# A change to a kernel

A Trainium2 kernel in raw Bass. Each change is traced through the code before it is run; then its result is given, and at the end why.

## The inputs

From the reference program:

~~~python
D_MODEL = 1024
BATCH = 1
SEQ = 512
DEPTH = 2
MIX_WIDTH = D_MODEL
POOL_WIDTH = MIX_WIDTH // 4
POOL_WINDOWS = (2, 4, 8, 16)
POOL_GROUPS = len(POOL_WINDOWS)
POOL_GROUP_DIM = POOL_WIDTH // POOL_GROUPS
HEAD_DIM = 64
ATTN_WIDTH = MIX_WIDTH - POOL_WIDTH
N_HEADS = ATTN_WIDTH // HEAD_DIM
DILATED_PATTERNS = ((128, 1), (512, 4), (2048, 16))
ROPE_THETA = 500000.0
ROPE_DIM = HEAD_DIM // 4
D_FF = 2816
IN_PROJ_WIDTH = POOL_WIDTH + 3 * ATTN_WIDTH
NORM_EPS = 1e-6
MASK_VALUE = -1e30
DEPTH_2 = 1
D_MIX = D_MODEL
D_A = D_MIX // 2
D_B = D_MIX - D_A
H_A = D_A // HEAD_DIM
H_B = D_B // HEAD_DIM
N_KV = 2
GQA = H_B // N_KV
D_KV = N_KV * HEAD_DIM
CHUNK = 128
CMP_BLOCK = 32
CMP_STRIDE = 16
CMP_HIDDEN = 256
SEL_BLOCK = 64
N_SELECT = 16
WINDOW = 512
Q_BLOCK = 128
N_GATES = 3
D_IN = 2 * D_A + D_B + 6 * D_KV + N_GATES * H_B
D_FF_2 = int(math.ceil(8 * D_MODEL / 3 / 256)) * 256
EPS = 1e-6
NEG = -1e30
FORCE = 1e4
_first_inputs = second_inputs
def setup_inputs(seed=0):
    out = dict(first_inputs(seed))
    for name, value in second_inputs(seed + 1).items():
        if name != "x":
            out[name + "_2"] = value
    return out
def setup_inputs(seed=0):
    import zlib
    import numpy as np
    out = dict(_drawn_inputs(seed))
    spreads = {}
    factors = {}
    for name, (base, spread) in spreads.items():
        noise = np.random.default_rng([zlib.crc32(name.encode()), seed]).standard_normal(out[name].shape)
        drawn = base * np.exp(spread * noise) if base else spread * noise
        out[name] = __import__('jax').numpy.asarray(drawn.astype(out[name].dtype))
    for name, factor in factors.items():
        out[name] = (out[name] * factor).astype(out[name].dtype)
    return out
~~~

## The kernel

This version passes the check below. Parts that the changes do not touch are left out, as marked.

~~~python
from contextlib import ExitStack
import numpy as np
import concourse.bass as bass
from concourse import mybir
F32 = mybir.dt.float32
F32R = mybir.dt.float32r
I32 = mybir.dt.int32
ALU = mybir.AluOpType
ACT = mybir.ActivationFunctionType
P = 128
T = 512
D = 1024
KT = D // P
DEPTH = 2
DFF = 2816
FT = DFF // P
NQ = T // P
HD = 64
EPS = 1e-6
SCALE = HD ** -0.5
NEG = -1e30
POOL_W = 256
PAIRS = 6
WINDOWS = (2, 4, 8, 16)
PAD = 8
POOL_OPS = 2 + 10
STEPS = PAIRS * 8
# ... lines 28 to 33 stand in the diff
NGATE = 24
SLABS = 16
U_FFN = 3 * FT
U_PROJ = 2 + 3 * PAIRS
U_OUT = KT
U_LAYER = 2 * U_FFN + U_PROJ + U_OUT
U_PROJ2 = 18
U_BLOCK2 = DEPTH * U_LAYER
U_ALL = U_BLOCK2 + U_PROJ2 + U_OUT + U_FFN
ORDER2 = [12, 13, 14, 8, 15, 16, 17, 9, 4, 5, 6, 10, 7, 0, 1, 2, 3, 11]
HEAD_ORDER = np.r_[0:8, 16:40, 8:16, 40:64]
ROPE_READS = 5
def down_bank(m):
    return 4 + m % 4
TILES2 = (3, 0, 2, 1)
STEPS2 = 64
FILL2 = 8 * (2,) + 4 * (3, 2, 3, 2, 3, 2, 2, 2) + (3, 3, 2, 2, 2) + 19 * (0,)
OUT_BANK = (0, 1, 2, 5, 3, 4, 7, 6)
Q_UNIT = (3, 7, 11, 17)
GV_UNIT = (8, 9, 10, 12)
GU_UNIT = (13, 14, 15, 16)
EVACUATED = {2: 1, 3: 2, 0: 3, 4: 4, 1: 5, **{n: n + 1 for n in range(5, U_PROJ2)}}
SHARED = ["gate_sums", "values0", "gate_turn", "hidden0", "values1", "hidden_turn0", "rows0", "keys", "hidden1",
          "hidden_turn1", "block_values", "rows1", "scores0", "weights0", "blocks0", "rows2", "blocks1",
          "gated0", "gated1", "gated2", "gated3", "rows3", "spatial0", "spatial1", "spatial2", "spatial3",
          "rows4", "scores1", "rows5", "weights1", "blocks2", "rows6", "blocks3", "rows7", "sums", "norm_rows"]
def written(name):
    return SHARED.index(name) + 1
def read_before(name):
    return SHARED.index(name)
def read_after(name):
    return SHARED.index(name) + 1
def shape_constants():
    p = np.arange(P)[:, None]
# ... lines 68 to 90 left out
def build(nc, d):
    ctx = ExitStack()
    with ctx:
        def sem(name):
            return ctx.enter_context(nc.semaphore(name))
        def sb(name, shape, dt=F32, at=ctx):
            return at.enter_context(nc.sbuf_tensor(name, shape, dt))
        xh = sb("xh", [P, KT, T], F32R)
# ... lines 99 to 101 left out
        wh = sb("wh", [P, 2, 8, P], F32R)
        wl = sb("wl", [P, 2, 8, P], F32R)
# ... lines 104 to 111 left out
        poolscale = sb("poolscale", [P, DEPTH, 2])
# ... lines 113 to 118 left out
        poolw = sb("poolw", [P, DEPTH, 2, HD], at=block1)
# ... lines 120 to 123 left out
        mh1 = sb("mh1", [P, KT, T], F32R, at=mix1)
        ml1 = sb("ml1", [P, KT, T], F32R, at=mix1)
# ... lines 126 to 128 left out
        ks = sb("ks", [P, 2, 2, T], F32R, at=mix1)
# ... lines 130 to 217 left out
        B = [ctx.enter_context(nc.psum_tensor(f"bank{i}", [P, T], F32)) for i in range(8)]
# ... lines 219 to 235 left out
        hi_split = sem("hi_split")
        split_done = sem("split_done")
        unit_used = sem("unit_used")
# ... lines 239 to 245 left out
        both_means = sem("both_means")
        root_done = sem("root_done")
        rstd_done = sem("rstd_done")
        gain12_set = sem("gain12_set")
        gu_evac = sem("gu_evac")
        silu_done = sem("silu_done")
        act_part = sem("act_part")
        act_done = sem("act_done")
        acc_done = sem("acc_done")
        trig = sem("trig")
        trig_act = sem("trig_act")
        tables_done = sem("tables_done")
        pool_step = sem("pool_step")
        pool_evac = sem("pool_evac")
        proj_read = sem("proj_read")
        qk_hi = sem("qk_hi")
        qk_lo = sem("qk_lo")
        v_evac = sem("v_evac")
        rope_a = sem("rope_a")
        rope_done = sem("rope_done")
        vt_done = sem("vt_done")
        vtok_done = sem("vtok_done")
        s_done = sem("s_done")
        dve_turn = sem("dve_turn")
        t_done = sem("t_done")
        exp_done = sem("exp_done")
        rec_done = sem("rec_done")
        rb_done = sem("rb_done")
        num_done = sem("num_done")
        on_done = sem("on_done")
        zeroed = sem("zeroed")
        ot_done = sem("ot_done")
        tr_done = sem("tr_done")
        pte_done = sem("pte_done")
# ... lines 280 to 286 stand in the diff
        half2 = sem("half2")
        gelu_done = sem("gelu_done")
        mean2 = sem("mean2")
        root2 = sem("root2")
        ss2_done = sem("ss2_done")
        rstd2_done = sem("rstd2_done")
        rs_part = sem("rs_part")
        rows_done = sem("rows_done")
        res_part = sem("res_part")
        wg_part = sem("wg_part")
        wg_done = sem("wg_done")
        hb_done = sem("hb_done")
        gate_b = sem("gate_b")
        gates_done = sem("gates_done")
        shift_done = sem("shift_done")
        blk_done = sem("blk_done")
        hid_mm = sem("hid_mm")
        k2_hi = sem("k2_hi")
        k2_low = sem("k2_low")
        q2_hi = sem("q2_hi")
        q2_low = sem("q2_low")
        s2_done = sem("s2_done")
        t2_done = sem("t2_done")
        exp2_done = sem("exp2_done")
        tr2_done = sem("tr2_done")
        pte2_done = sem("pte2_done")
        pv2_done = sem("pv2_done")
        num2_done = sem("num2_done")
        o2_add = sem("o2_add")
        rec2_part = sem("rec2_part")
        rec2_done = sem("rec2_done")
        rb2_done = sem("rb2_done")
        shared_written = sem("shared_written")
        shared_read = sem("shared_read")
# ... lines 321 to 349 left out
        def _(sp):
            def load_pair(pair, e, first):
                if not first:
                    sp.wait_ge(split_done, pair * 2 - 2)
# ... lines 354 to 390 left out
        def _(pool):
            E = PAD + T + PAD
            low, high = slice(0, HD), slice(HD, P)
            inner = slice(PAD, PAD + T)
            add, mul, sub = ALU.add, ALU.mult, ALU.subtract
            pool_ops = [
# ... lines 397 to 399 left out
                (win[high, 1, inner], win[high, 0, PAD - 1:PAD + T - 1],
                 win[high, 0, PAD + 1:PAD + T + 1], add),
                (win[high, 0, inner], win[high, 1, inner], invcount[high, 0, :], mul),
# ... lines 403 to 405 left out
                (win16[high, inner], win[high, 1, PAD - 4:PAD + T - 4],
                 win[high, 1, PAD + 4:PAD + T + 4], add),
                (win[low, 1, inner], win[low, 1, inner], invcount[low, 1, :], mul),
                (win[high, 1, inner], win16[high, inner], invcount[high, 1, :], mul),
                (padded[:, :, inner], win[:, :, inner], padded[:, :, inner], sub),
            ]
            def pool_op(l, n, u):
# ... lines 413 to 416 left out
                pool.wait_ge(split_done, u + 1)
# ... lines 418 to 420 left out
            def split_units(i, beside=lambda n, u: None):
                for e in range(2):
                    for h in range(2):
# ... lines 424 to 426 left out
                        pool.wait_ge(unit_used, u + 1)
                        nc.gpsimd.nop().then_inc(split_begun, 1)
                        src = raw[:, e, h, :].rearrange("p (k n) -> p k n", k=8)
                        nc.gpsimd.tensor_scalar(wh[:, h, :, :], src, 1.0, 1.0, ALU.mult, ALU.mult)\
                            .then_inc(hi_split, 1)
                        pool.wait_ge(hi_split, u + 1)
                        nc.gpsimd.tensor_tensor(wl[:, h, :, :], src, wh[:, h, :, :].bitcast(F32),
                                                ALU.subtract).then_inc(split_done, 1)
                        beside(2 * e + h, u)
            with pool.Fori(0, DEPTH) as l:
                with pool.Fori(0, U_FFN // 4 + 1) as i:
                    split_units(l * (U_LAYER // 4) + i)
                nc.gpsimd.memset(kl[:, :, :, :].bitcast(F32), 0.0).then_inc(zeroed, 1)
                nc.gpsimd.memset(padded[:, :, :], 0.0).then_inc(zeroed, 1)
                nc.gpsimd.memset(win[:, :, :], 0.0).then_inc(zeroed, 1)
                split_units(l * (U_LAYER // 4) + (U_FFN // 4 + 1))
                split_units(l * (U_LAYER // 4) + (U_FFN // 4 + 2), lambda n, u: pool_op(l, n - 1, u) if n else None)
                for group in range(2):
                    split_units(l * (U_LAYER // 4) + (U_FFN // 4 + 3 + group), lambda n, u: pool_op(l, 4 * group + n + 3, u)
                                if 4 * group + n + 3 < len(pool_ops) else None)
                with pool.Fori(U_FFN // 4 + 5, U_LAYER // 4) as i:
                    split_units(l * (U_LAYER // 4) + i)
            with pool.Fori(U_BLOCK2 // 4, U_ALL // 4) as i:
                split_units(i)
        @block.tensor
        def _(pe):
            pe.nop().then_inc(unit_used, 2)
            pe.nop().then_inc(tr_done, 3)
            pe.nop().then_inc(pv_done, 2)
            def split_product(bank, slot, k, rh, rl, start, stop):
                mm = nc.tensor.matmul(bank, wh[:, slot, k, :], rh, start=start, stop=False)
                mm = nc.tensor.matmul(bank, wh[:, slot, k, :], rl, start=False, stop=False)
                return nc.tensor.matmul(bank, wl[:, slot, k, :], rh, start=False, stop=stop)
            def sum_of_sums(prep, bank, sums=rstd):
                pe.wait_ge(ones_in, 16)
                pe.wait_ge(sq_used, prep * 8 + 12)
# ... lines 463 to 471 stand in the diff
                        mm = nc.tensor.matmul(banks[e][:, :], wh[:, e, k, :], xl[:, k, :], start=False,
                                              stop=(k == KT - 1))
                    mm.then_inc(unit_used, 1)
# ... lines 475 to 488 stand in the diff
                    if k == 0:
                        pe.wait_ge(split_done, u + 1)
                    mm = split_product(bank[:, :], slot, k, hi[:, k, :], lo[:, k, :], k == 0, k == KT - 1)
                if ks[-1] == KT - 1:
                    mm.then_inc(unit_used, 1)
            def feed_forward(n, prep, ready, u0):
                first_units(ready, u0, B[0:2], lambda: sum_of_sums(prep, B[7]))
                unit_blocks(u0 + 2, 0, B[2], range(KT))
                unit_blocks(u0 + 3, 1, B[3], range(KT))
                with pe.Fori(1, FT // 2) as i:
                    for j in range(4):
                        pe.wait_ge(gu_evac, i * 4 + (n * 2 * FT + (j - 3)))
                        unit_blocks(i * 4 + (u0 + j), j % 2, B[j], range(KT))
                for m in range(KT):
                    if m >= 4:
                        pe.wait_ge(x_done, (ready + 1) * 8 + (m - 3))
                    for f in range(FT):
                        unit, k = divmod(m * FT + f, KT)
                        if m == 0:
                            pe.wait_ge(act_done, f + 1 + n * FT)
                        if k == 0:
                            pe.wait_ge(split_done, unit + 1 + (u0 + 2 * FT))
                        mm = split_product(B[down_bank(m)][:, :], unit % 2, k, acth[:, f, :], actl[:, f, :],
                                           f == 0, f == FT - 1)
                        if k == KT - 1:
                            mm.then_inc(unit_used, 1)
                        elif f == FT - 1:
                            mm.then_inc(acc_done, 1)
            def mixer1(l):
                u0 = l * U_LAYER + U_FFN
                first_units(l * 3 + 1, u0, B[0:2], lambda: sum_of_sums(l * 3 + 1, B[7]))
                unit_blocks(u0 + 2, 0, B[6], range(KT))
                for n, bank in ((3, B[3]), (4, B[4])):
                    unit_blocks(u0 + n, n % 2, bank, range(KT))
                def fill(j, work, count):
                    slot = (1 + j) % 2
                    for n, k in [work.pop(0) for _ in range(count)]:
                        if k == 0:
                            pe.wait_ge(proj_read, l * U_PROJ + (2 if j == 0 and n < 2 else j * 3 + (4 + n)))
                        unit_blocks(u0 + (5 + j * 3 + n), (slot + n) % 2, B[(slot + n) % 2], [k])
                def scores(g):
# ... lines 530 to 535 left out
                    nc.tensor.matmul(o[:, :], qs[:, e, a, i:i + P], ks[:, e, a, :], start=True, stop=False)
                    nc.tensor.matmul(o[:, :], qs[:, e, a, i:i + P], kl[:, e, a, :], start=False, stop=True)\
                        .then_inc(s_done, 1)
                def value_turn(j):
                    pe.wait_ge(v_evac, l * PAIRS + (j + 1))
                    pe.wait_ge(on_done, l * PAIRS + (j + 1))
                    for kt in range(NQ):
                        tr = nc.tensor.transpose(B[6][:, kt * P:(kt + 1) * P], vraw[:, kt * P:(kt + 1) * P], ident[:, :])
                    tr.then_inc(vt_done, 1)
                def turn(g):
                    pe.wait_ge(exp_done, l * STEPS + (g + 1))
                    pe.wait_ge(pte_done, l * STEPS + (g + 1))
                    for kt in range(NQ):
                        tr = nc.tensor.transpose(B[(3, 4)[g % 2]][:, kt * P:(kt + 1) * P],
                                                 sc[:, g % 3, kt * P:(kt + 1) * P], ident[:, :])
                    tr.then_inc(tr_done, 1)
                def values(h):
                    j, half = h // 2, h % 2
                    if half == 0:
                        pe.wait_ge(vtok_done, l * PAIRS + (j + 1))
                        pe.wait_ge(num_done, l * PAIRS + (j + 1))
                    pe.wait_ge(pte_done, l * STEPS + (4 * h + 6))
                    q = 2 * P * half
                    for kt in range(NQ):
                        for a in range(2):
                            r = slice(HD * a, HD * (a + 1))
                            mm = nc.tensor.matmul(B[7][r, q:q + 2 * P], vtok[:, j % 2, kt, r], turned(h)[:, 4 * a + kt, :],
                                                  start=(kt == 0), stop=(kt == NQ - 1))
                    mm.then_inc(pv_done, 1)
                def reciprocal_rows(j):
                    pe.wait_ge(rb_done, l * PAIRS + (j + 1))
                    pe.wait_ge(vtok_done, l * PAIRS + min(j + 2, PAIRS))
                    for i in range(NQ):
                        tr = nc.tensor.transpose(B[6][:, i * P:(i + 1) * P],
                                                 recb[:, 2 * i:2 * i + 2, :].rearrange("p h d -> p (h d)"), ident[:, :])
                    tr.then_inc(ot_done, 1)
# ... lines 572 to 591 stand in the diff
                            pe.wait_ge(proj_read, l * U_PROJ + 5)
                        if g >= 2:
                            turn(g - 2)
                        if s == 2 and j > 0:
                            values(2 * j - 1)
                        if s == 3 and j > 0:
# ... lines 598 to 620 stand in the diff
                feed_forward(l * 2 + 1, l * 3 + 2, l * 3 + 2, l * U_LAYER + (U_FFN + U_PROJ + U_OUT))
            u0 = U_BLOCK2
            def both_sums():
                sum_of_sums(7, B[5])
                sum_of_sums(7, B[6], cos)
            first_units(6, u0, B[0:2], both_sums)
            for n in range(2, 5):
                unit_blocks(u0 + n, n % 2, B[n], range(KT))
            shared = B[6]
            def claim(name):
                pe.wait_ge(shared_read, read_before(name))
            def gate_sums():
                pe.wait_ge(both_means, 2)
                pe.wait_ge(wg_done, 1)
                for k in range(KT):
                    o = shared[0:NGATE, :]
                    nc.tensor.matmul(o, wgh[:, k, :], xh[:, k, :], start=(k == 0), stop=False)
                    nc.tensor.matmul(o, wgh[:, k, :], xl[:, k, :], start=False, stop=False)
                    mm = nc.tensor.matmul(o, wgl[:, k, :], xh[:, k, :], start=False, stop=(k == KT - 1))
                mm.then_inc(shared_written, 1)
            def gate_turn():
                pe.wait_ge(gate_b, 1)
                claim("gate_turn")
                for i in range(NQ):
                    tr = nc.tensor.transpose(shared[:, NGATE * i:NGATE * (i + 1)], graw[0:NGATE, i * P:(i + 1) * P],
                                             ident[0:NGATE, 0:NGATE])
                tr.then_inc(shared_written, 1)
            def value_turn2(c):
                pe.wait_ge(evac2, EVACUATED[(4, 6)[c]])
                claim(f"values{c}")
                for kt in range(NQ):
                    tr = nc.tensor.transpose(shared[:, kt * P:(kt + 1) * P], vs2[:, kt * P:(kt + 1) * P], ident[:, :])
                tr.then_inc(shared_written, 1)
            def hidden(which):
# ... lines 655 to 657 left out
                for s in range(SLABS):
                    mm = nc.tensor.matmul(shared[0:NKV * NCMP, 0:CH], blk[:, which, s, :], w1[:, s, :],
                                          start=(s == 0), stop=(s == SLABS - 1))
                mm.then_inc(shared_written, 1)
                pe.wait_ge(shared_written, written(f"hidden{which}"))
                pe.nop().then_inc(hid_mm, 1)
# ... lines 664 to 669 left out
            def compressed_keys():
                claim("keys")
                for m in range(2):
                    mm = nc.tensor.matmul(shared[:, 0:NKV * NCMP], w2k[:, m, :], hid[:, m, :],
                                          start=(m == 0), stop=(m == 1))
                mm.then_inc(shared_written, 1)
            def compressed_values():
                claim("block_values")
                for kv in range(NKV):
                    for m in range(2):
                        mm = nc.tensor.matmul(shared[0:NCMP, HD * kv:HD * (kv + 1)],
                                              hid[:, m, NCMP * kv:NCMP * (kv + 1)], w2v[:, m, :],
                                              start=(m == 0), stop=(m == 1))
                mm.then_inc(shared_written, 1)
            def compressed_scores(g):
# ... lines 685 to 687 left out
                for hh in range(4):
                    slot, a = (2 * g + hh // 2) % 3, hh % 2
                    for i in range(NQ):
                        o = shared[:, P * i + 32 * hh:P * i + 32 * hh + 32]
                        nc.tensor.matmul(o, qs2[:, slot, a, i * P:(i + 1) * P], kch[:, g, :], start=True, stop=False)
                        mm = nc.tensor.matmul(o, qs2[:, slot, a, i * P:(i + 1) * P], kcl[:, g, :], start=False, stop=True)
                mm.then_inc(shared_written, 1)
            def compressed_turn(g):
                pe.wait_ge(cp_done, g + 1)
                claim(f"weights{g}")
# ... lines 698 to 701 left out
            def compressed_output(pair):
                pe.wait_ge(vz_part, 4)
                claim(f"blocks{pair}")
                for a in range(2):
                    mm = nc.tensor.matmul(shared[HD * a:HD * a + HD, :], vcz[:, pair // 2, 2 * (pair % 2) + a, :], ptc[:, :],
                                          start=True, stop=True)
                mm.then_inc(shared_written, 1)
# ... lines 709 to 714 left out
            def spatial(t):
# ... lines 716 to 718 left out
                for h in range(2):
                    for c in range(NQ):
                        mm = nc.tensor.matmul(shared[HD * h:HD * (h + 1), c * P:(c + 1) * P],
                                              gvtok[:, c, P * t + HD * h:P * t + HD * (h + 1)], wst[:, 2 * t + h, :],
                                              start=True, stop=True)
                mm.then_inc(shared_written, 1)
# ... lines 725 to 747 left out
            def values2(w):
# ... lines 749 to 756 left out
                for kt in range(i + 1):
                    for a in range(2):
                        mm = nc.tensor.matmul(B[7][HD * a:HD * (a + 1), i * P:(i + 1) * P], vall[:, v % 2, kt, kv:kv + HD],
                                              pt2[:, a, kt * P:(kt + 1) * P], start=(kt == 0), stop=(kt == i))
                mm.then_inc(pv2_done, 1)
# ... lines 762 to 769 left out
            def fill2(count):
                for n, k in [work2.pop(0) for _ in range(count)]:
                    if k == 0:
                        pe.wait_ge(evac2, EVACUATED[n - 2 if n >= 7 else n - 5])
                    unit_blocks(u0 + n, n % 2, B[(n - 5) % 2], [k])
            def token_sums(n, bank, src, start, stop):
                for i in range(NQ):
                    mm = nc.tensor.matmul(bank[:, i:i + 1], src[:, i * P:(i + 1) * P], ones[:, 0:1], start=start, stop=stop)
                return mm
# ... lines 779 to 782 left out
            def out_half(unit, js):
                uo = u0 + U_PROJ2
                for j in js:
# ... lines 786 to 788 left out
                    if j == 0:
                        pe.wait_ge(split_done, uo + unit + 1)
                    pe.wait_ge(ml2_done, k + 1)
                    mm = split_product(B[OUT_BANK[m]][:, :], unit % 2, j, mh2[:, k, :], ml2[:, k, :], k == 0, k == KT - 1)
                    if j == 7:
                        mm.then_inc(unit_used, 1)
                    elif k == KT - 1:
                        mm.then_inc(acc2_done, 1)
# ... lines 797 to 859 left out
            for i in range(NQ):
# ... lines 861 to 864 left out
                mm = nc.tensor.matmul(o, vs2[:, i * P:(i + 1) * P], ones[:, 0:1], start=False, stop=True)
            mm.then_inc(shared_written, 1)
# ... lines 867 to 877 left out
            feed_forward(4, 8, 8, u0 + (U_PROJ2 + U_OUT))
            sum_of_sums(9, B[0])
        @block.scalar
        def _(act):
            act.dma_start(gains[:, :, :, :], d["gains"]).then_inc(gains_in, 16)
            act.dma_start(ones[:, :], d["c_ones"]).then_inc(ones_in, 16)
            act.nop().then_inc(pte_done, 2)
            act.nop().then_inc(num_done, 1)
            act.nop().then_inc(pte2_done, 2)
# ... lines 887 to 895 left out
            def scaled_parts(prep, gains_of):
                for m in range(KT):
                    act.wait_ge(x_done, prep * 8 + (m + 1))
                    nc.scalar.activation(xh[:, m, :], x[:, m, :], ACT.Identity, scale=gains_of(m))\
# ... lines 900 to 911 left out
            def high_k(pair, e, a):
                act.wait_ge(rope_done, pair * 2 + 2)
                for b in (a, 1 - a):
                    nc.scalar.activation(ks[HD * b:HD * (b + 1), e, a, :], qk[HD * a:HD * (a + 1), 1, :], ACT.Copy)\
                        .then_inc(qk_hi, 1)
            def mixer1(l):
# ... lines 918 to 922 left out
                    act.wait_ge(tr_done, l * STEPS + (g + 4))
                    act.wait_ge(pv_done, l * HALVES + (h + 1))
                    nc.scalar.activation(turned(h)[:, 4 * a:4 * a + 4, P * i:P * (i + 1)],
                                         B[(3, 4)[g % 2]][:, :].rearrange("p (k n) -> p k n", k=NQ), ACT.Copy)\
                        .then_inc(pte_done, 1)
                def spread_reciprocals(j):
                    act.wait_ge(rec_done, l * PAIRS + (j + 1))
                    nc.scalar.activation(recb[:, :, :], srec[:, :].rearrange("p (c a) -> p c a", a=1)
                                         .to_broadcast([P, 8, HD]), ACT.Copy).then_inc(rb_done, 1)
                def numerators(j):
                    act.wait_ge(pv_done, l * HALVES + (2 * j + 4))
                    nc.scalar.activation(on[:, :], B[7][:, :], ACT.Copy).then_inc(num_done, 1)
                def high_output(j):
                    act.wait_ge(on_done, l * PAIRS + (j + 3))
                    nc.scalar.activation(mh1[:, 2 + j, :], on[:, :], ACT.Copy).then_inc(mh_done, 1)
                for j in range(PAIRS):
                    e, more = j % 2, j < PAIRS - 1
                    for s in range(8):
                        g = 8 * j + s
                        if g >= 2:
                            copy_turn(g - 2)
                        if s == 6 and more:
                            high_k(l * PAIRS + (j + 1), 1 - e, 0)
                        act.wait_ge(t_done, l * STEPS + (g + 3))
                        nc.scalar.activation(sc[:, g % 3, :], sc[:, g % 3, :], ACT.Exp, bias=smin[:, s:s + 1],
                                             scale=-1.0, accum_out=sden[:, e, s:s + 1]).then_inc(exp_done, 1)
                        if s == 1 and j > 0:
                            spread_reciprocals(j - 1)
                        if s == 2:
                            act.wait_ge(vt_done, l * PAIRS + (j + 1))
                            nc.scalar.activation(vtok[:, e, :, :], B[6][:, :].rearrange("p (k n) -> p k n", k=NQ),
                                                 ACT.Copy).then_inc(vtok_done, 1)
                        if s == 3 and j > 0:
# ... lines 956 to 969 stand in the diff
                spread_reciprocals(PAIRS - 1)
                numerators(PAIRS - 1)
                high_output(PAIRS - 1)
            def angles():
                act.wait_ge(trig, 4)
                nc.scalar.activation(sin[:, :], sin[:, :], ACT.Sin).then_inc(trig_act, 1)
                act.wait_ge(trig, 7)
                nc.scalar.activation(cos[:, :], cos[:, :], ACT.Sin).then_inc(trig_act, 1)
            act.wait_ge(gains_in, 16)
            for l in range(DEPTH):
                scaled_parts(l * 3, lambda m: gains[:, l, 0, m:m + 1])
                if l == 0:
                    for dst, name in ((ident, "c_ident"), (gains2, "gains2"), (band, "c_band"),
                                      (invcount, "c_invcount"), (poolw, "poolw"), (poolscale, "poolscale")):
                        act.dma_start(dst[tuple([slice(None)] * len(dst.shape))], d[name]).then_inc(const_in, 16)
                    act.dma_start(sin[:, :].bitcast(I32), d["positions"].to_broadcast([P, T])).then_inc(pos_in, 16)
                    act.dma_start(ropecol[:, :], d["c_rope"]).then_inc(pos_in, 16)
                root(l * 3)
                feed_forward(l * 2)
                if l == 0:
                    angles()
                prepare(l * 3 + 1, lambda m: gains[:, l, 1, m:m + 1])
                mixer1(l)
                prepare(l * 3 + 2, lambda m: gains[:, l, 2, m:m + 1])
                feed_forward(l * 2 + 1)
            act.wait_ge(gain12_set, 1)
            for m in range(KT):
                act.wait_ge(x_done, 6 * 8 + (m + 1))
                nc.scalar.activation(xh[:, m, :], x[:, m, :], ACT.Identity, scale=gain12[:, m:m + 1])\
                    .then_inc(xh_done, 1)
                squares(6 * 8 + 2 * m, x[:, m, :])
                squares(6 * 8 + 2 * m + 1, x[:, m, :], gains2[:, 0, m:m + 1])
            root(6)
# ... lines 1003 to 1051 left out
            def compressed_copy(g):
                act.wait_ge(shared_written, written(f"weights{g}"))
# ... lines 1054 to 1161 left out
        def _(dve):
            V = nc.vector
            dve.nop().then_inc(t_done, 2)
            dve.nop().then_inc(ml_done, 1)
            dve.nop().then_inc(on_done, 2)
            dve.nop().then_inc(sq_used, 4)
            dve.nop().then_inc(t2_done, 2)
# ... lines 1169 to 1210 left out
            def add_squares(at, to, first):
                dve.wait_ge(sq_done, at + 1)
                if first:
                    V.tensor_copy(to[:, :], square_place(at)).then_inc(sq_used, 1)
                else:
                    dve.wait_ge(sq_used, at + 4 - (to is cos))
                    V.tensor_tensor(to[:, :], to[:, :], square_place(at), ALU.add).then_inc(sq_used, 1)
            def low_part(ready, m, g):
                dve.wait_ge(xh_done, ready * 8 + (m + 1))
                V.scalar_tensor_tensor(xl[:, m, :], x[:, m, :], g, xh[:, m, :].bitcast(F32), ALU.mult, ALU.subtract)\
# ... lines 1221 to 1236 left out
            def feed_forward(n):
                def evacuate(f, e):
                    if not isinstance(f, int):
                        dve.wait_ge(act_done, f + (n * FT - 1))
                    for j, dst in ((0, gn), (1, un)):
                        dve.wait_ge(unit_used, f * 2 + (ffn_unit[0] + (j + 3)))
# ... lines 1243 to 1264 left out
            def down_done(n, u0):
                def done(m):
                    unit, k = divmod(m * FT + FT - 1, KT)
                    if k == KT - 1:
                        return unit_used, u0 + (2 * FT + unit + 3)
                    return acc_done, n * 6 + (m + 1 if m < 3 else m)
                return done
            def mixer1(l):
                u0 = l * U_LAYER + U_FFN
# ... lines 1274 to 1279 left out
                def rope(pair, which, u, bank, part=None):
                    n = pair * 2 + which
                    if part != 1:
                        dve.wait_ge(unit_used, u + 3)
# ... lines 1284 to 1286 left out
                        V.tensor_tensor(ropet[32 * b:32 * b + 32, 0, :], bank[32 * a:32 * a + 32, :],
                                        sinr[32 * a:32 * a + 32, :], ALU.mult).then_inc(rope_a, 1)
                    if part != 0:
                        dve.wait_ge(rope_a, n * ROPE_READS + ROPE_READS)
                        dve.nop().then_inc(proj_read, 1)
                        V.tensor_tensor(qk[:, which, :], ropet[:, 0, :], ropet[:, 1, :], ALU.add)\
                            .then_inc(rope_done, 1)
                        dve.wait_ge(rope_done, n + 1)
                def low_q(pair, e):
                    dve.wait_ge(qk_hi, pair * 6 + 2)
                    for a in range(2):
                        r, o = slice(HD * a, HD * (a + 1)), slice(HD * (1 - a), HD * (2 - a))
                        V.scalar_tensor_tensor(qs[o, e, a, :], qk[r, 0, :], -SCALE, qs[r, e, a, :].bitcast(F32),
                                               ALU.mult, ALU.subtract).then_inc(qk_lo, 1)
                def low_k(pair, e, a):
                    r = slice(HD * a, HD * (a + 1))
                    dve.wait_ge(qk_hi, pair * 6 + (2 * a + 4))
                    V.tensor_tensor(kl[r, e, a, :], qk[r, 1, :], ks[r, e, a, :].bitcast(F32), ALU.subtract)\
                        .then_inc(qk_lo, 1)
                def v_out(pair, u, bank):
                    dve.wait_ge(unit_used, u + 3)
                    V.tensor_tensor(vraw[:, :], bank[:, :], rstd[:, :], ALU.mult).then_inc(v_evac, 1)
                    dve.wait_ge(v_evac, pair + 1)
                    dve.nop().then_inc(proj_read, 1)
                rope(l * PAIRS, 0, u0, B[0])
                rope(l * PAIRS, 1, u0 + 1, B[1])
                low_q(l * PAIRS, 0)
                low_k(l * PAIRS, 0, 0)
                low_k(l * PAIRS, 0, 1)
                dve.nop().then_inc(dve_turn, 1)
                def pool_out(t):
                    dve.wait_ge(unit_used, u0 + (t + 6))
                    V.tensor_tensor(padded[:, t, PAD:PAD + T], B[3 + t][:, :], rstd[:, :], ALU.mult)\
                        .then_inc(pool_evac, 1)
# ... lines 1321 to 1328 stand in the diff
                    V.reciprocal(srec[:, :], sden[:, j % 2, :]).then_inc(rec_done, 1)
                def normalise(j):
                    dve.wait_ge(num_done, l * PAIRS + (j + 2))
                    dve.wait_ge(ot_done, l * PAIRS + (j + 1))
                    V.tensor_tensor(on[:, :], on[:, :], B[6][:, :], ALU.mult).then_inc(on_done, 1)
                def low_output(j, done):
                    dve.wait_ge(mh_done, l * 8 + done)
                    V.tensor_tensor(ml1[:, 2 + j, :], on[:, :], mh1[:, 2 + j, :].bitcast(F32), ALU.subtract)\
                        .then_inc(ml_done, 1)
                for j in range(PAIRS):
                    e, more = j % 2, j < PAIRS - 1
                    pair, u = l * PAIRS + (j + 1), u0 + (5 + j * 3)
                    slot = (1 + j) % 2
                    for s in range(8):
                        g = 8 * j + s
                        dve.wait_ge(s_done, l * STEPS + (g + 1))
                        dve.wait_ge(tr_done, l * STEPS + (g + 1))
                        dve.nop().then_inc(dve_turn, 1)
                        off = 384 - P * (s // 2)
                        V.tensor_tensor_reduce(sc[:, g % 3, :], B[(5, 2)[g % 2]][:, :], band[:, off:off + T], 1.0,
                                               3.0e38, ALU.add, ALU.min, smin[:, s:s + 1]).then_inc(t_done, 1)
                        if s == 0:
                            v_out(l * PAIRS + j, u0 + (2 + j * 3 if j == 0 else 4 + j * 3), B[6 if j == 0 else j % 2])
                        if j == 0 and s < 2:
                            pool_out(s)
                        if s == 1 and j > 0:
                            reciprocals(j - 1)
                        if s == 4 and j > 0:
                            normalise(j - 1)
                        if s in (2, 3) and more:
                            rope(pair, 0, u, B[slot], s - 2)
                        if s in (4, 5) and more:
                            rope(pair, 1, u + 1, B[1 - slot], s - 4)
                        if s == 6 and more:
                            low_q(pair, 1 - e)
# ... lines 1364 to 1375 stand in the diff
                dve.wait_ge(x_in[part], 16)
                dve.nop().then_inc(x_done, 2)
            dve.wait_ge(gains_in, 16)
            first = prepared(0, 0, lambda m: gains[:, 0, 0, m:m + 1])
            for m in range(KT):
                first(m)
            for l in range(DEPTH):
                uf, uo = l * U_LAYER, l * U_LAYER + (U_FFN + U_PROJ)
                inverse_rms(l * 3, l * 3, B[7])
                ffn_unit[0] = uf
                feed_forward(l * 2)
                if l == 0:
                    angles()
                updates(0.5, down_done(l * 2, uf), prepared(l * 3 + 1, l * 3 + 1, lambda m: gains[:, l, 1, m:m + 1]),
                        down_bank)
                inverse_rms(l * 3 + 1, l * 3 + 1, B[7])
                mixer1(l)
                updates(1.0, lambda m: (unit_used, uo + (m + 3)),
                        prepared(l * 3 + 2, l * 3 + 2, lambda m: gains[:, l, 2, m:m + 1]))
                inverse_rms(l * 3 + 2, l * 3 + 2, B[7])
                ffn_unit[0] = uo + U_OUT
                feed_forward(l * 2 + 1)
                if l < DEPTH - 1:
                    updates(0.5, down_done(l * 2 + 1, uo + U_OUT),
                            prepared(l * 3 + 3, l * 3 + 3, lambda m: gains[:, l + 1, 0, m:m + 1]), down_bank)
            V.tensor_tensor(gain12[:, :], gains2[:, 0, :], gains2[:, 1, :], ALU.mult).then_inc(gain12_set, 1)
            dve.wait_ge(gain12_set, 1)
            def twice_normed(m):
                low_part(6, m, gain12[:, m:m + 1])
                add_squares(6 * 8 + 2 * m, rstd, m == 0)
                add_squares(6 * 8 + 2 * m + 1, cos, m == 0)
            updates(0.5, down_done(3, uo + U_OUT), twice_normed, down_bank)
            u0 = U_BLOCK2
            dve.wait_ge(const2_in, 16 * N_CONST2)
# ... lines 1410 to 1420 left out
            dve.nop().then_inc(mean_done, 1)
# ... lines 1422 to 1424 left out
            def keys2(n):
                dve.wait_ge(unit_used, u0 + n + 3)
# ... lines 1427 to 1435 left out
                dve.nop().then_inc(evac2, 1)
            def evacuate2(n, dst):
                dve.wait_ge(unit_used, u0 + n + 3)
# ... lines 1439 to 1445 left out
            def shift2(which):
                dve.wait_ge(unit_used, u0 + which + 3)
# ... lines 1448 to 1454 left out
                dve.nop().then_inc(evac2, 1)
# ... lines 1456 to 1505 left out
            def compressed_keys():
# ... lines 1507 to 1513 left out
                dve.nop().then_inc(kc_done, 1)
            def compressed_values():
# ... lines 1516 to 1521 left out
                dve.nop().then_inc(shared_read, 1)
# ... lines 1523 to 1567 left out
            def token_means(n, sums, last):
                V.tensor_scalar(rs4[:, n, :], sums, 1.0 / 512, EPS, ALU.mult, ALU.add).then_inc(last, 1)
# ... lines 1570 to 1583 left out
            def residual_inverse(n):
                dve.wait_ge(root_done, 8)
                V.reciprocal(rstd2[:, P * n:P * n + P], rstd2[:, P * n:P * n + P]).then_inc(res_part, 1)
                if n == 3:
                    dve.wait_ge(res_part, 4)
                    dve.nop().then_inc(rstd_done, 1)
# ... lines 1590 to 1723 left out
            dve.nop().then_inc(mean2, 1)
# ... lines 1725 to 1731 left out
            dve.nop().then_inc(shared_read, 1)
# ... lines 1733 to 1735 left out
            def out_done2(m):
                if m >= 6:
                    return unit_used, uo + m + 3
                return (unit_used, uo + 3 + m // 2 + 3) if m % 2 else (acc2_done, m // 2 + 1)
# ... lines 1740 to 1748 left out
def lay_out(inputs):
# ... lines 1750 to 1782 left out
    out = {
# ... lines 1784 to 1788 left out
        "poolw": a["pool_w"].reshape(DEPTH, 2, P, HD).transpose(2, 0, 1, 3),
        "poolscale": tiles(a["pool_scale"]),
# ... lines 1791 to 1815 left out
~~~

## The check

Each version is built for the chip and then run in the instruction-level simulator with its race detector on. The run must end, and the outputs must be finite and agree with the reference within bounds. A version can fail by a data race, a semaphore race, a deadlock, NaN or inf, wrong values, a read of memory that it has not written, or a refusal by the build. The simulator fills memory that was never written with NaN and refuses most reads of bytes that still belong to an earlier tile.

## Change 1, to the kernel above

~~~diff
--- before.py
+++ after.py
@@ -28,6 +28,7 @@
 HALVES = PAIRS * 2
 SQUARE_BANK = 4
 FILL = (4, 4, 4, 4, 2, 2, 2, 2)
+OUT_EARLY = {0: (2, 3), 1: (4,), 2: (5,), 6: (0,)}
 NKV = 2
 NCMP = (T - 32) // 16 + 1
 CH = 256
@@ -280,7 +281,6 @@
         pv_done = sem("pv_done")
         poolmm_done = sem("poolmm_done")
         out_turn = sem("out_turn")
-        pe_turn = sem("pe_turn")
         mh_done = sem("mh_done")
         ml_done = sem("ml_done")
         evac2 = sem("evac2")
@@ -463,9 +463,11 @@
                 nc.tensor.matmul(bank[:, :], ones[:, :], sums[:, :], start=True, stop=True).then_inc(ss_done, 1)
             def first_units(prep, u, banks, sums):
                 ready = prep if prep < 8 else prep - 1
-                def high(e, k):
-                    nc.tensor.matmul(banks[e][:, :], wh[:, e, k, :], xh[:, k, :], start=(k == 0), stop=False)
-                    nc.tensor.matmul(banks[e][:, :], wl[:, e, k, :], xh[:, k, :], start=False, stop=False)
+                def high(e, ks, weights=(wh, wl)):
+                    for k in ks:
+                        for w in weights:
+                            nc.tensor.matmul(banks[e][:, :], w[:, e, k, :], xh[:, k, :], start=(k == 0 and w is wh),
+                                             stop=False)
                 def low(e):
                     for k in range(KT):
                         pe.wait_ge(xl_done, ready * 8 + (k + 1))
@@ -475,14 +477,15 @@
                 pe.wait_ge(split_done, u + 1)
                 for k in range(KT):
                     pe.wait_ge(xh_done, ready * 8 + (k + 1))
-                    high(0, k)
+                    high(0, [k])
+                pe.wait_ge(hi_split, u + 2)
+                high(1, range(6), [wh])
                 pe.wait_ge(split_done, u + 2)
-                for k in range(4):
-                    high(1, k)
+                high(1, range(2), [wl])
                 low(0)
                 sums()
-                for k in range(4, KT):
-                    high(1, k)
+                high(1, range(2, 6), [wl])
+                high(1, range(6, KT))
                 low(1)
             def unit_blocks(u, slot, bank, ks, hi=xh, lo=xl):
                 for k in ks:
@@ -572,20 +575,32 @@
                 def pooled_map(t):
                     pe.wait_ge(pool_step, (l + 1) * POOL_OPS)
                     pe.wait_ge(proj_read, (l + 1) * U_PROJ)
-                    pe.nop().then_inc(pe_turn, 1)
+                    if t:
+                        pe.wait_ge(ml_done, l * 8 + 6)
                     for h in (0, HD):
-                        mm = nc.tensor.matmul(B[t][h:h + HD, :], poolw[h:h + HD, l, t, :],
+                        mm = nc.tensor.matmul(B[1][h:h + HD, :], poolw[h:h + HD, l, t, :],
                                               padded[h:h + HD, t, PAD:PAD + T], start=True, stop=True)
                     mm.then_inc(poolmm_done, 1)
+                def out_blocks(m, ks_, first=False, last=False):
+                    for k in ks_:
+                        start, stop = first and k == ks_[0], last and k == ks_[-1]
+                        if start:
+                            pe.wait_ge(split_done, u0 + (U_PROJ + m) + 1)
+                        pe.wait_ge(ml_done, l * 8 + (k if 1 < k < 6 else {0: 6, 1: 7, 6: 8, 7: 9}[k]))
+                        mm = split_product(B[m][:, :], m % 2, k, mh1[:, k, :], ml1[:, k, :], start, stop)
+                        if stop:
+                            mm.then_inc(unit_used, 1)
                 for j in range(PAIRS):
                     work = [(n, k) for n in range(3) for k in range(KT)] if j < PAIRS - 1 else []
                     for s in range(8):
                         g = 8 * j + s
-                        if s == 0 and work:
+                        if (s == 0 or g == 1) and work:
                             fill(j, work, FILL[s])
                         scores(g)
-                        if s > 0 and work:
+                        if s > 0 and g != 1 and work:
                             fill(j, work, FILL[s])
+                        if j == PAIRS - 1 and s in OUT_EARLY:
+                            out_blocks(0, OUT_EARLY[s], s == 0)
                         if s == 1:
                             value_turn(j)
                         if g == 2:
@@ -598,23 +613,20 @@
                             reciprocal_rows(j - 1)
                         if s == 6:
                             values(2 * j)
-                        if j == PAIRS - 1 and s in (4, 5):
-                            pooled_map(s - 4)
+                        if j == PAIRS - 1 and s in (1, 4):
+                            pooled_map(s // 4)
                 turn(STEPS - 2)
+                out_blocks(1, (2, 3), True)
                 turn(STEPS - 1)
-                def out_blocks(m, ks_):
-                    unit_blocks(u0 + (U_PROJ + m), m % 2, B[m], ks_, mh1, ml1)
-                pe.wait_ge(ml_done, l * 8 + 8)
-                out_blocks(0, range(2))
+                out_blocks(0, (1,))
                 values(HALVES - 1)
                 reciprocal_rows(PAIRS - 1)
-                out_blocks(0, range(2, KT - 1))
-                out_blocks(1, range(2))
-                pe.wait_ge(ml_done, l * 8 + 9)
-                out_blocks(0, [KT - 1])
-                out_blocks(1, range(2, KT))
+                out_blocks(0, (6,))
+                out_blocks(1, (4, 5, 0, 1, 6))
+                out_blocks(0, (7,), False, True)
+                out_blocks(1, (7,), False, True)
                 for m in range(2, KT):
-                    out_blocks(m, range(KT))
+                    out_blocks(m, range(KT), True, True)
             for l in range(DEPTH):
                 feed_forward(l * 2, l * 3, l * 3, l * U_LAYER)
                 mixer1(l)
@@ -956,14 +968,14 @@
                             numerators(j - 1)
                         if s == 4 and more:
                             high_q(l * PAIRS + (j + 1), 1 - e)
-                        if s == 5 and j > 0:
+                        if s == (5 if more else 6) and j > 0:
                             high_output(j - 1)
                         if s == 6 and more:
                             high_k(l * PAIRS + (j + 1), 1 - e, 1)
-                        if s >= 6 and not more:
-                            t = s - 6
+                        if s in (2, 5) and not more:
+                            t = s // 5
                             act.wait_ge(poolmm_done, l * 2 + (t + 1))
-                            nc.scalar.activation(mh1[:, t, :], B[t][:, :], ACT.Identity,
+                            nc.scalar.activation(mh1[:, t, :], B[1][:, :], ACT.Identity,
                                                  scale=poolscale[:, l, t:t + 1]).then_inc(mh_done, 1)
                 copy_turn(STEPS - 2)
                 copy_turn(STEPS - 1)
@@ -1321,8 +1333,8 @@
                     dve.wait_ge(pool_evac, l * 2 + (t + 1))
                     dve.nop().then_inc(proj_read, 1)
                 def pool_low(t):
-                    dve.wait_ge(mh_done, l * 8 + (t + 6))
-                    V.scalar_tensor_tensor(ml1[:, t, :], B[t][:, :], poolscale[:, l, t:t + 1],
+                    dve.wait_ge(mh_done, l * 8 + (t + 5))
+                    V.scalar_tensor_tensor(ml1[:, t, :], B[1][:, :], poolscale[:, l, t:t + 1],
                                            mh1[:, t, :].bitcast(F32), ALU.mult, ALU.subtract).then_inc(ml_done, 1)
                 def reciprocals(j):
                     dve.wait_ge(exp_done, l * STEPS + (8 * j + 8))
@@ -1364,12 +1376,11 @@
                             low_k(pair, 1 - e, 0)
                         if s == 7 and more:
                             low_k(pair, 1 - e, 1)
+                        if s in (3, 6) and not more:
+                            pool_low(s // 6)
                         if s == 7 and j > 0:
-                            low_output(j - 1, j)
-                        if s == 7 and not more:
-                            pool_low(0)
+                            low_output(j - 1, j if more else 7)
                 reciprocals(PAIRS - 1)
-                pool_low(1)
                 normalise(PAIRS - 1)
                 low_output(PAIRS - 1, 8)
             for part in range(4):
~~~

### Trace

1. The hunks in order.
 - `OUT_EARLY = {0: (2, 3), 1: (4,), 2: (5,), 6: (0,)}` is added; semaphore `pe_turn` is dropped.
 - `first_units`: `high` takes a list of k and a choice of weights. Unit 1 starts its `wh` products after `hi_split >= u+2`; the `wl` products follow `split_done >= u+2`.
 - `pooled_map`: both t use B[1]; t=1 waits `ml_done >= l*8+6`; the `pe_turn` nop goes.
 - `out_blocks` is rewritten with per-k `ml_done` waits. Unit 0's blocks (B[0], slot 0) are spread over j=5.
 - `fill` for g=1 moves ahead of `scores(1)`.
 - ScalarE: the pool copies move to s=2 and s=5 of j=5, and `high_output(4)` to s=6.
 - VectorE: `pool_low` moves to s=3 and s=6, `low_output(4)` stays at s=7 with `mh_done` target 7.

2. `first_units`, by k. Unit 0 is unchanged. Unit 1 gets `wh` for 0..5 (start at k=0, since `w is wh`), `wl` for 0..1, `wl` for 2..5, then both for 6..7, then `low(1)` with stop at k=7. Each of 16 products occurs once. Is xh ready? The k loop has already waited `xh_done` to `ready*8+8`. Is `hi_split >= u+2` a sound wait? GpSimd alone increments it, once per unit, and waits for `hi_split >= u+1` itself before the subtract, so the increments are serial; u+2 means unit u+1's `wh` slot is written. Slot 1 is the right slot if u is even: U_FFN=66, U_PROJ=20, U_OUT=8, U_LAYER=160, all even. The GpSimd subtract reads `wh` while TensorE reads it, two reads. Overwriting `wh` for unit u+3 waits `unit_used`, which comes after `low(1)`.

3. `banks` are B[0:2], and `sums` uses B[7], or B[5] and B[6]. Two open groups in separate banks do not disturb one another's bits. The bank 1 product now begins earlier than before, though after unit 0's 16 products. B[1]'s last reader before it: for mixer1, the feed-forward's B[1] evacuation preceded the down product by act_done; for the FFN after the mixer, the out unit 1 was read by `updates` at m=1 and `xh_done` for all eight follows. That closes the bank.

4. `ml_done` by count, l=0. VectorE starts with 1 from `dve.nop().then_inc(ml_done, 1)`. `low_output(j-1)` for j=1..4 at s=7 gives 2,3,4,5 for slots k=2,3,4,5 (`ml1[:, 2+j]`). Then in j=5: pool_low(0) at s=3 gives 6, pool_low(1) at s=6 gives 7, low_output(4) at s=7 gives 8 (k=6), low_output(5) gives 9 (k=7). The map: k=2 waits 2, 3 waits 3, 4 waits 4, 5 waits 5, 0 waits 6, 1 waits 7, 6 waits 8, 7 waits 9. All agree. For l=1 the base is 8, with 9 carried: k=2 waits 10. Agrees.

5. `mh_done`: does it match? ScalarE: high_output j=0..3 at j=1..4 gives 1..4; in j=5, the copies at s=2 and s=5 give 5 and 6, high_output(4) at s=6 gives 7, high_output(5) gives 8. VectorE: pool_low(t) waits t+5, so 5 and 6; low_output(4) waits 7; low_output(5) waits 8; low_output(j-1, j) waits 1..4. Right.
 Does `high_output(4)` at s=6 break something with `on`? It reads `on` after `on_done >= l*PAIRS+(4+3)`: normalise(4) at VectorE s=4 of j=5. The next writer of `on` is numerators(5) after the loop on ScalarE, in a position after high_output(4) in program order; VectorE's low_output(4) also reads `on` at s=7. Does numerators(5) wait for low_output(4)? Its printed wait is `pv_done >= 2*5+4 = 14`, initial 2, so 12 real, thus after `values(11)`. `values(11)` has half 1, so it waits only `pte_done`. In the old code `pe.wait_ge(ml_done, l*8+8)` stood before `values(HALVES - 1)`, and in the old numbering low_output(4), the first `ml_done` increment of s=7, gave 6, and pool_low(0) and pool_low(1) gave 7 and 8. So 8 covered low_output(4)'s read of `on`.

6. In the new code, what stands before `values(HALVES - 1)`? `out_blocks(0, (1,))` waits `ml_done >= l*8+7`, which is pool_low(1) at s=6, before low_output(4). So no wait there covers low_output(4). `turn(STEPS-1)` waits `exp_done >= l*STEPS+48`, and g=47's Exp on ScalarE waits `t_done >= 47+3`, i.e. VectorE's tensor_tensor_reduce at j=5, s=7, which precedes low_output(4) in VectorE order. So Exp 47 can end before low_output(4) even begins.
 For earlier j: low_output(j-1) at s=7, numerators(j) runs at j+1, s=3, after Exp of g=8(j+1)+s needing a later VectorE reduce. Program order on VectorE's queue lies between there, and the `t_done` of a later instruction; the detector's notion of completion may hold by the in-order engine.

7. Is low_output(4) closed by another chain? After the loop VectorE does reciprocals(5), normalise(5), low_output(5). numerators(5) on ScalarE follows `spread_reciprocals(5)` in program order, and that waits `act.wait_ge(rec_done, l*PAIRS+6)`. `rec_done`'s sixth increment is `reciprocals(5)`, issued on VectorE after low_output(4): `V.reciprocal(srec...)`, with a wait on `exp_done`. The VectorE queue is strict FIFO by the Trainium skill's account of the vector engine, and the next operation does not start until the pipe drains, apart from the short overlap it describes. low_output(4) only reads `on`; its read is complete when a later VectorE instruction has finished. So reciprocals(5) done implies low_output(4) has read `on`. This chain orders numerators(5), and it is the same kind as the chain for j<5 (rec_done of reciprocals(j) precedes).

8. B[1] in j=5. Its prior user is the fill of j=4: slot (1+4)%2=1, so units n=0,2 in B[1], n=1 in B[0]. Unit n=2 (v of pair 5) in B[1] is read by v_out at j=5, s=0, from `B[j % 2]`=B[1]. `pooled_map(0)` at s=1 waits `proj_read >= (l+1)*20`. Count of proj_read: 12 rope, 6 v_out, 2 pool_out = 20. The last is v_out(5) at s=0, whose nop follows `v_evac`. B[0] early: out_blocks(0,(2,3), True) at s=0 overwrites B[0], last held by unit n=1 of j=4 (k of pair 5), read by rope(pair,1) at j=4, s=4/5. Does PE wait? The block waits `split_done >= u0+21` and `ml_done >= l*8+2`, then for k=3 only `l*8+3`. `ml_done` 5 is not required. But scores(40), before it at s=0, needs qk of pair 5: its lines 530 to 535 are left out, yet it reads qs and kl made from rope's output, necessarily waiting on `qk_lo`/`qk_hi`. low_k follows `rope_done`, so the rope reads of B[0] are done.

9. Slot 0 for out unit 0: u0+U_PROJ is even, so slot 0; the split of it needs `unit_used` for the unit two earlier, projection n=1 of pair 5; done in j=4. Its GpSimd placement: the pool ops are fixed to earlier groups, so no stall on j=5. Unit 1 (slot 1) needs projection unit 19 used, finished in j=4. No cycle. Unit order: out unit 0 ends before unit 1's stop, so `unit_used` counts stay in order.

10. Cycle check in j=5. PE s=1: pooled_map(0); ScalarE s=2 copies; VectorE s=3 pool_low(0) gives `ml_done` 6; PE s=4 pooled_map(1) waits 6. VectorE s=3 has first the reduce g=43, which needs scores(43), issued at PE s=3. ScalarE s=2 copy follows its vtok step. All precede. ScalarE s=5 copy, VectorE s=6 pool_low(1) needs scores(46), and PE s=6 `out_blocks(0,(0,))` waits 6 only. After the loop, `out_blocks(1,(2,3),True)` writes B[1], still read by pool_low(1)?

11. pool_low(1) reads B[1] at s=6 on VectorE. PE's `out_blocks(1, (2, 3), True)` comes after `turn(46)` and waits `ml_done` 2 and 3 only. turn(46) waits `exp_done >= 47`, the Exp of g=46, needing the reduce 46, which precedes pool_low(1) at s=6 in VectorE order. scores(47) is gated by left-out lines: it uses bank (5,2)[1] last read by reduce 45. The `dve_turn` nop at s=7 sits after pool_low(1) and is sequencer-only; it follows waits `s_done >= 48` (scores 47). If scores(47) waits `dve_turn`, the value must not need the nop that itself waits scores(47); g=46's nop precedes pool_low(1).
 What of `pte_done`? turn(46) waits `pte_done >= 47`, real copy 45 through the initial 2, minus: copy_turn(44). ScalarE at s=6 does copy_turn(44), then Exp 46; the pool copy at s=5 is before. So ScalarE's B[1] read is ordered, VectorE's is not by these.

12. Is there any other gate? `split_done` for unit 1 concerns GpSimd, `tr_done` and `values(10)` at s=6 wait `pte_done`. `reciprocal_rows(4)` waits rec/rb work from s=1. None come from VectorE after pool_low(1). The wait `ml_done >= l*8+7` stands in `out_blocks(0, (1,))`, after the B[1] write. Timing: Exp 46 on ScalarE and PE turn(46) run while VectorE does pool_low(1) after reduce 46; scores(47) may be before. Ordering rests on chance; a TensorE write and VectorE read in one bank would be a PSUM collision by the Trainium skill.

13. Weighing: the counts close, the `on` reuse closes through `rec_done`, but bank 1 is rewritten by `out_blocks(1, (2, 3), True)` with no printed wait for pool_low(1). A race on B[1] is the forecast, unless the unseen wait in `scores` covers it, which step 11 makes unlikely.

Verdict before the run: it fails with a data race (chance of passing: 22 in 100).

### Result

The version failed with a data race.

~~~text
PsumBankConflict: PSUM bank conflict (core 0): PE WRITE(bank1) and the earlier DVE READ(bank1) both use PSUM bank 1, partitions 0-31, and nothing orders them: the earlier instruction is DVE instruction #384 and engine PE is only synchronized with DVE instructions through #383.
Prior Instruction I-11714 : DVE TensorScalarPtr wait:S[mh_done]>=6 out=[dt.float32r@ml1_set+512:[[4096, 128], [1, 512]]] in=[dt.float32@bank1_set:[[512, 128], [1, 512]], dt.float32@poolscale_set+1:[[4, 128], [1, 1]], dt.float32@mh1_set+512:[[4096, 128], [1, 512]]] op0=AluOpType.mult reverse0=False op1=AluOpType.subtract reverse1=False apply_transpose=False is_tensor_scalar_addr=False is_scalar_tensor_tensor=True is_tensor_tensor_scan=False negate_second_output=False  update:S[ml_done]++1
Current Instruction I-2592 :  PE Matmult wait:S[ml_done]>=2 out=[dt.float32@bank1_set:[[512, 128], [1, 512]]] in=[dt.float32r@mh1_set+1024:[[4096, 128], [1, 512]], dt.float32r@wh_set+1280:[[2048, 128], [1, 128]]] start_tensor_calc=True stop_tensor_calc=False tile_size=(128, 128) tile_position=(0, 0) 
~~~

## Trying a fix

Step 11 found this fault: PE's `Matmult` with `ml_done>=2` is the first of `out_blocks(1, (2, 3), True)`. DVE instruction #384, with `mh_done>=6`, is `pool_low(1)`, which reads bank1. PE is ordered only through #383, so count `l * 8 + 7` must precede that write.

~~~diff
--- before.py
+++ after.py
@@ -617,4 +617,5 @@
                             pooled_map(s // 4)
                 turn(STEPS - 2)
+                pe.wait_ge(ml_done, l * 8 + 7)
                 out_blocks(1, (2, 3), True)
                 turn(STEPS - 1)
~~~

Count 7 is the increment of `pool_low(1)` itself, and its `mh_done` wait also covers the ScalarE read of B[1]. Deadlock is unlikely: `pool_low(1)` needs reduce 46 and `pooled_map(1)`, both fed by PE work before the wait. The later k waits stay valid. The remaining risk is a second fault that the first one hid, chiefly at `on` or in left-out lines. Chance of passing: 88 in 100.

The patched version passed the check.

The pass confirms that the added wait orders the B[1] rewrite and that no second fault stops the check; the patched version was not run on a chip. It cures the fault, since count 7 is posted by the read itself. It gives up starting k=2 and 3 of out unit 1 before `pool_low(1)` ends. `turn(STEPS - 1)` could not start before that in any case: it waits for Exp 47, which needs reduce 47, and VectorE issues that after `pool_low(1)`. The early unit 0 blocks stay, and no other printed place needs mending.

## Why change 1 failed

The rule comes from the message and the Trainium skill's PSUM page: TensorE writing and VectorE reading one bank and quadrant together collide, and the reads mostly return wrong data. The original kernel waited `ml_done >= l*8 + 8`, its count for `pool_low(1)`, before any `out_blocks`. A run on a chip could return wrong values whenever the two overlap; no such run is shown.

The trace in hindsight. Steps 11 and 12 decided it, and they hold.

Step 8 rested on the left-out lines of `scores` for the reads of B[0], and steps 11 and 13 on the same lines for a hidden wait. The failing run shows that no hidden wait ordered B[1]. The patched version keeps the early `out_blocks(0, (2, 3), True)`, the `on` reuse of step 7 and the `hi_split` start of step 2, so the check accepts all three.

To carry over. When an accumulation is split and its first part is moved earlier, check that the first matmul is ordered, by its own wait or by an earlier chain, after the last reader of its bank as well as after its operands, above all where the same change drops the wait that covered that reader.
